# A change to a kernel

A Trainium2 kernel in raw Bass. Each change is traced through the code before it is run; then its result is given, and at the end why.

## The inputs

From the reference program:

~~~python
D_MODEL = 1024
BATCH = 1
SEQ = 256
DEPTH = 1
GRID_W = 64
CTX_LEN = 256
HEAD_DIM = 64
ATTN_HEADS = 8
ATTN_KV_HEADS = 2
GQA_GROUP = ATTN_HEADS // ATTN_KV_HEADS
RET_HEADS = 8
ATTN_WIDTH = ATTN_HEADS * HEAD_DIM
KV_WIDTH = ATTN_KV_HEADS * HEAD_DIM
RET_WIDTH = RET_HEADS * HEAD_DIM
MIX_WIDTH = ATTN_WIDTH + RET_WIDTH
IN_PROJ_WIDTH = ATTN_WIDTH + 2 * KV_WIDTH + 4 * RET_WIDTH
SPLITS = (ATTN_WIDTH, ATTN_WIDTH + KV_WIDTH, ATTN_WIDTH + 2 * KV_WIDTH,
          ATTN_WIDTH + 2 * KV_WIDTH + RET_WIDTH, ATTN_WIDTH + 2 * KV_WIDTH + 2 * RET_WIDTH,
          ATTN_WIDTH + 2 * KV_WIDTH + 3 * RET_WIDTH)
FFN_HIDDEN = -(-8 * D_MODEL // (3 * 256)) * 256
N_MOD = 6
QBLOCK = 128
RET_CHUNK = 128
ROPE_BASE = 10000.0
ATTN_SCALE = HEAD_DIM ** -0.5
EPS = 1e-6
D_MIX = D_MODEL
HGRN_W = D_MIX // 2
CONV_W = D_MIX - HGRN_W
HGRN_HEADS = 4
HGRN_DV = HGRN_W // HGRN_HEADS
HGRN_DK = 128
HGRN_F = HGRN_HEADS * HGRN_DK
CONV_GROUPS = 8
CONV_K = 3
CHUNK = 64
def setup_inputs(seed=0):
    out = dict(first_inputs(seed))
    for name, value in second_inputs(seed + 1).items():
        if name != "x":
            out[name + "_2"] = value
    return out
def setup_inputs(seed=0):
    import zlib
    import numpy as np
    out = dict(_drawn_inputs(seed))
    spreads = {}
    factors = {'g_post_mix': 2.733,
     'g_post_ffn': 2.841,
     'q_norm_g': 8.0,
     'k_norm_g': 8.0,
     'ffn1_norm_2': 5.902,
     'mix_norm_2': 2.919,
     'lb_param_2': 8.0,
     'hgrn_out_norm_2': 8.0,
     'xattn_norm_2': 8.0,
     'mem_norm_2': 8.0,
     'ffn2_norm_2': 24.046,
     'final_norm_2': 8.085}
    for name, (base, spread) in spreads.items():
        noise = np.random.default_rng([zlib.crc32(name.encode()), seed]).standard_normal(out[name].shape)
        drawn = base * np.exp(spread * noise) if base else spread * noise
        out[name] = __import__('jax').numpy.asarray(drawn.astype(out[name].dtype))
    for name, factor in factors.items():
        out[name] = (out[name] * factor).astype(out[name].dtype)
    return out
~~~

## The kernel

This version passes the check below. Parts that the changes do not touch are left out, as marked.

~~~python
from contextlib import ExitStack
import numpy as np
import concourse.bass as bass
from concourse import mybir
F32 = mybir.dt.float32
F32R = mybir.dt.float32r
I32 = mybir.dt.int32
ALU = mybir.AluOpType
ACT = mybir.ActivationFunctionType
AX = mybir.AxisListType
P = 128
T = 256
TB = T // P
D = 1024
# ... lines 15 to 21 left out
UP = FFN // 256
# ... lines 23 to 25 left out
EPS = 1e-6
# ... lines 27 to 31 left out
W_OUT = W_IN + 11
W_UP = [W_OUT + 4, 0, 0]
W_DN = [W_UP[0] + 2 * UP, 0, 0]
W_UP[1] = W_DN[0] + UP
# ... lines 36 to 40 left out
W_UP[2] = W_O + 4
# ... lines 42 to 86 left out
def shape_constants():
# ... lines 88 to 95 left out
    rows = lambda a: np.broadcast_to(a, (P, a.shape[-1]))
    ctx_dist = np.stack([T - 1 - i, T - 1 - (i + P), i, i + P], axis=1)
    inv = (10000.0 ** (-np.arange(HD // 4, dtype=np.float32) / (HD // 4))).astype(np.float32)
    row, col = np.floor(t / 64), t % 64
    ang = np.concatenate([row[:, None] * inv, col[:, None] * inv], axis=1).astype(np.float32)
    cos, sin = np.cos(ang), np.sin(ang)
    tiles = lambda a: a.reshape(TB, P, HD).transpose(1, 0, 2).reshape(P, TB * HD)
    first = np.concatenate([fwd, bwd, rows(t + 1), rows(T - t), ctx_dist,
# ... lines 104 to 129 left out
def plan_banks():
# ... lines 131 to 134 left out
    def ffn(f):
# ... lines 136 to 140 left out
        for tb in range(TB):
            for half in range(2):
                plan.streamed(("down", f, tb, half), tb * 2 + half)
# ... lines 144 to 148 left out
        for tb in range(TB):
# ... lines 150 to 156 left out
        for tile, bank in enumerate(banks):
# ... lines 158 to 182 left out
    for c in range(2):
        for tb in range(TB):
            plan.streamed(("mix_out", tb, c), tb * 2 + c)
    for q in range(4):
        plan.signalled(("gain_row", q), 4 + q % 2)
# ... lines 188 to 191 left out
    four_transposes("ffn1T")
# ... lines 193 to 196 left out
        for tb, bank in enumerate(banks):
# ... lines 198 to 218 left out
        for tb in range(TB):
# ... lines 220 to 222 left out
        for tb in range(TB):
# ... lines 224 to 226 left out
        for tb in range(TB):
# ... lines 228 to 230 left out
        for tb in range(TB):
# ... lines 232 to 234 left out
        for tb in range(TB):
# ... lines 236 to 239 left out
def two_blocks_kernel(nc, io):
# ... lines 241 to 244 left out
    def sem(name):
        if name not in named:
            named[name] = sems.enter_context(nc.semaphore(name))
        return named[name]
    with sems, stack:
        def sb(name, shape, dt=F32):
            return stack.enter_context(nc.sbuf_tensor(name, shape, dt))
        raw = sb("raw", [P, RING, UNIT])
        w_hi = sb("w_hi", [P, RING, UNIT], F32R)
        w_lo = sb("w_lo", [P, RING, UNIT], F32R)
        x = sb("x_res", [P, TB, D])
        hT_hi = sb("hT_hi", [P, KC, T], F32R)
        hT_lo = sb("hT_lo", [P, KC, T], F32R)
        xn = sb("xn", [P, TB, D])
        rows = sb("rows", [P, TB, D])
        memKT = sb("memKT", [P, KC, T])
        memV = sb("memV", [P, TB, D])
        fixed = sb("fixed", [P, 2 * P])
# ... lines 263 to 268 stand in the diff
        silu_c = sb("silu_c", [P, KC, 2])
        mod = sb("mod", [P, 48, 2])
        a_mix = sb("a_mix", [P, KC, 2])
        a_ffn = sb("a_ffn", [P, KC])
        gain_col = sb("gain_col", [P, 2, KC])
        shifted_T = sb("shifted_T", [P, 2, 2 * T])
        ident = fixed[:, 0:P]
        ones = fixed[:, P:2 * P]
        def col(name, a=0, b=None):
            lo, hi = COLS[name]
            return cols[:, lo + a:(lo + b if b is not None else hi)]
# ... lines 280 to 291 left out
        arena = sb("arena", [P, ARENA])
# ... lines 293 to 304 left out
        krT = xn[:].rearrange("p b d -> p (b d)").rearrange("p (h t) -> p h t", t=T)
        acc_a = carve(0, 2, 2, 512)
        const1 = carve(at, N_CONST1); at += N_CONST1
        vr = carve(at, 4, 512); ctx_in = carve(at, TB, D); at += 2048
        kava = carve(at, 4, 256); at += 1024
        staged = carve(at, 4, 512); mem_in = carve(at, TB, D)
# ... lines 311 to 313 left out
        krn = carve(at, TB, 512); y_mix = carve(at, TB, D); at += 1024
        qrn = carve(at, TB, 512); at += 1024
        qan = carve(at, TB, 512); at += 1024
        k_fb = carve(at, 2, TB, 512); mem_k = carve(at, TB, D)
# ... lines 318 to 324 left out
        ctx_decay = sb("ctx_decay", [P, 4, HEADS])
        lg_rows = sb("lg_rows", [P, 16])
        lg_pairs = sb("lg_pairs", [P, 8])
        head_ss = sb("head_ss", [P, 16])
        head_rms = sb("head_rms", [P, 16])
        head_rstd = sb("head_rstd", [P, 16])
        row_max = sb("row_max", [P, 16])
        row_sum = sb("row_sum", [P, 16])
        row_inv = sb("row_inv", [P, 16])
# ... lines 334 to 337 left out
        y_ffn = carve(2 * 2 * UP * T + 3 * TB * 256, TB, D)
# ... lines 339 to 350 left out
        head_row = rows[:, 1, 0:512]
# ... lines 352 to 354 left out
        qk_dec = [xn[:, b, :] for b in range(2)]
        mq = carve(0, TB, D)
# ... lines 357 to 359 left out
        bank = [stack.enter_context(nc.psum_tensor(f"bank{b}", [P, 512], F32)) for b in range(8)]
# ... lines 361 to 366 left out
        split_used = sem("split_used")
        def free(eng, name):
            b, k, _ = plan.of[name]
            if k:
                eng.wait_ge(bank_read[b], k)
            return bank[b]
        def filled(eng, name):
            b, _, s = plan.of[name]
            eng.wait_ge(bank_full[b], s + 1)
            return bank[b]
        def read_out(eng, name):
            b, k, _ = plan.of[name]
            eng.wait_ge(bank_read[b], k + 1)
        def bank_of(name):
            return bank[plan.of[name][0]]
        def full_sem(name):
            return bank_full[plan.of[name][0]]
        def read_sem(name):
            return bank_read[plan.of[name][0]]
        def raw_free(sp, u):
            kind, n = STREAM[u - RING]
            if kind == "w":
                sp.wait_ge(split_ready, n + 1)
            else:
                sp.wait_ge(mod_used, n + 1)
        acc_b = rows[:, 0, :].rearrange("p (a n) -> p a n", n=512)
        def heads_bc(ap, n, d):
# ... lines 394 to 401 stand in the diff
                return
            last = {"mix_out": W_OUT + 2, "mix2_out": W_OUT2 + 2, "mem_out": W_O + 1}
            step = {"mix_out": 1, "mix2_out": 1, "mem_out": 2}
            unit = W_DN[name[1]] + UP - 1 if name[0] == "down" else last[name[0]] + step[name[0]] * c
            eng.wait_ge(split_used, unit + 1)
        def x_added(name):
            return lambda eng: [read_out(eng, (*name, tb, c)) for tb in range(TB) for c in range(2)]
        shift_buf = lambda k: shifted_T[:, k % 2, :].rearrange("p (a t) -> p a t", t=T)
        block = stack.enter_context(nc.Block())
        @block.sync
        def _(sp):
# ... lines 413 to 436 left out
            for tb in range(TB):
                sp.wait_ge(sem("out_ready"), tb + 1)
                sp.dma_start(io["out"][tb], xn[:, tb, :]).then_inc(sem("stored"), 16)
# ... lines 440 to 453 left out
        def _(act):
            chained = [0]
            def chain(ins):
                chained[0] += 1
                ins.then_inc(sem("act_chain"), 1)
                act.wait_ge(sem("act_chain"), chained[0])
# ... lines 460 to 480 left out
            norms = [0]
            def norm_stats(src, ready):
                ready(act)
                n = norms[0]
                norms[0] += 1
                if n:
                    act.wait_ge(sem("norm_rstd"), n)
                act.activation(xn_junk[0], src[:, 0, :], ACT.Square, accum_out=ssq[:, 0:1]).then_inc(sem("norm_ss_a"), 1)
                act.wait_ge(sem("norm_ss_a"), n + 1)
                act.wait_ge(sem("norm_ss_v"), n + 1)
                act.activation(rms[:, :], ssq[:, :], ACT.Sqrt, scale=1.0 / D, bias=eps[:, 0:1]).then_inc(sem("norm_rms"), 1)
                act.wait_ge(sem("norm_rstd"), n + 1)
            xn_junk = [rows[:, 0, :]]
            def norm_scale(src, dst):
                act.activation(dst[:, 0, :], src[:, 0, :], ACT.Copy, scale=rstd[:, 0:1]).then_inc(sem("xn_a"), 1)
            def split_T(stage, gain=None, shifted=False, hi=hT_hi, n=4, qs=None, first=0):
                for q in qs or range(n):
# ... lines 498 to 506 left out
                    else:
                        act.activation(hi[:, 2 * q, :], b[:, 0:T], ACT.Copy, scale=gain[:, 2 * q:2 * q + 1])
                        act.activation(hi[:, 2 * q + 1, :], b[:, T:2 * T], ACT.Copy, scale=gain[:, 2 * q + 1:2 * q + 2])\
                            .then_inc(sem("T_hi"), 1)
            shifts = [0]
            def copy_out(name, dst, func=ACT.Copy, n=512, scale=1.0):
                act.activation(dst, bank_of(name)[:, 0:n], func, scale=scale).then_inc(read_sem(name), 1)
# ... lines 514 to 516 left out
            act.activation(silu_c[:].rearrange("p k c -> p (k c)"), col("cond"), ACT.Silu).then_inc(sem("silu_c"), 1)
            act.activation(lg_rows[:, :], col("decay_rows"), ACT.Exp).then_inc(sem("lg_exp"), 1)
            act.activation(lg_pairs[:, :], col("decay_pairs"), ACT.Exp).then_inc(sem("lg_exp"), 1)
            split_T("memT", col("mem_norm"))
            split_to(2)
            norm_stats(mem_in, lambda e: e.wait_ge(sem("mem_loaded"), 16))
            split_to(4)
            norm_stats(x, lambda e: e.wait_ge(sem("x_loaded"), 16))
            norm_scale(x, xn)
            act.wait_ge(sem("rstd_mem"), 1)
            for c in range(4):
# ... lines 528 to 531 left out
                for tb in range(TB):
                    dst = (mem_k if c < 2 else memV)[:, tb, (c % 2) * 512:(c % 2 + 1) * 512]
                    copy_out(("kv", c, tb), dst, scale=rstd_mem[:, tb:tb + 1])
                if c == 0:
                    norm_stats(ctx_in, lambda e: e.wait_ge(sem("ctx_loaded"), 16))
                    norm_scale(ctx_in, rows)
                if c == 2:
                    act.wait_ge(sem("lg_neg"), 2)
                    act.wait_ge(sem("const1_loaded"), 16)
                    for fb in range(2):
                        for jb in range(TB):
                            a = act.activation(ctx_decay[:, 2 * fb + jb, :], lg_rows[:, 8 * fb:8 * fb + 8], ACT.Exp,
                                               scale=c1("ctx_dist", 2 * fb + jb, 2 * fb + jb + 1))
                            a.then_inc(sem("ctx_decay"), 1)
            split_to(W_IN + 1)
            for q in range(4):
                b = filled(act, ("keyT", q))
                act.activation(memKT[:, 2 * q:2 * q + 2, :].rearrange("p a t -> p (a t)"), b[:, :], ACT.Copy)\
                    .then_inc(read_sem(("keyT", q)), 1)
# ... lines 551 to 554 left out
            for part, v, n in [("kr", 0, 2), ("vr", 2, 2), ("kava", 4, 1), ("qa", 5, 2), ("qr", 7, 2)]:
                split_to(W_IN + {"kr": 4, "vr": 5, "kava": 6, "qa": 8, "qr": 9}[part])
                used(W_IN + v + n - 1)
                if part == "kr":
                    for tile in range(4):
                        copy_out((part, tile), staged[:, tile, :])
                elif part == "vr":
                    for tile in range(4):
                        copy_out((part, tile), vr[:, tile, :])
                elif part == "kava":
                    for tile in range(4):
                        copy_out((part, tile), kava[:, tile, :], n=256)
                    act.wait_ge(sem("ka_ss"), 1)
                    act.activation(head_rms[:, 0:8], head_ss[:, 0:8], ACT.Sqrt, scale=1.0 / HD, bias=eps[:, 0:1])\
                        .then_inc(sem("ka_rms"), 1)
                elif part == "qr":
                    for tb in range(TB):
                        copy_out((part, tb), staged[:, 2 + tb, :])
                else:
                    act.wait_ge(sem("kr_done"), 1)
                    for tb in range(TB):
                        copy_out((part, tb), staged[:, tb, :])
                    act.wait_ge(sem("qa_ss"), 1)
                    act.activation(head_rms[:, :], head_ss[:, :], ACT.Sqrt, scale=1.0 / HD, bias=eps[:, 0:1])\
                        .then_inc(sem("qa_rms"), 1)
            for q in range(2):
                b = filled(act, ("krT", q))
                for e in range(2):
                    half = slice(64 * e, 64 * e + 64)
                    ins = act.activation(krT.rearrange("p (n e) t -> p n e t", e=2)[half, 2 * q:2 * q + 2, e, :],
                                         b[half, :].rearrange("p (n t) -> p n t", t=T), ACT.Copy)
                ins.then_inc(read_sem(("krT", q)), 1)
            b = filled(act, ("kaT", 0))
            for e in range(2):
                half = slice(64 * e, 64 * e + 64)
                ins = act.activation(kaT[half, e, :], b[half, :], ACT.Copy)
            ins.then_inc(read_sem(("kaT", 0)), 1)
            def queries_out(name, dst, qs=(0, 1)):
                for q in qs:
                    b = filled(act, (name, q))
                    act.activation(dst[:, 2 * q:2 * q + 2, :].rearrange("p a t -> p (a t)"), b[:, :], ACT.Copy)\
                        .then_inc(read_sem((name, q)), 1)
            queries_out("qaT", qaT)
            split_to(W_IN + 10)
            def attention_probs(s):
# ... lines 600 to 602 left out
                act.activation(probs[:, s % 2, :], bank_of(("scores", s))[:, :], ACT.Exp, scale=HD ** -0.5,
                               bias=row_max[:, s:s + 1], accum_out=row_sum[:, s:s + 1]).then_inc(read_sem(("scores", s)), 1)
# ... lines 605 to 609 left out
            def query_decays(r):
                if r:
                    act.wait_ge(sem("q_decayed"), r)
                act.activation(q_dec[:, 0, :], c1("from_start"), ACT.Exp, scale=lg_pairs[:, r // 2:r // 2 + 1])
                act.activation(q_dec[:, 1, :], c1("to_end"), ACT.Exp, scale=lg_pairs[:, 4 + r // 2:5 + r // 2])\
# ... lines 615 to 617 left out
            for s in range(2 * HEADS):
# ... lines 619 to 621 left out
                act.activation(probsT[:, s % 2, :], b[:, :], ACT.Copy).then_inc(read_sem(("probsT", s)), 1)
# ... lines 623 to 626 left out
                if s == GR_STEP:
                    act.wait_ge(sem("rope_done"), 6)
                    used(W_IN + 10)
                    for tb in range(TB):
                        copy_out(("gr", tb), silu_gr[:, tb, :])
# ... lines 632 to 639 left out
            for tb in range(TB):
                act.activation(hT_hi[:, 0:4, tb * P:(tb + 1) * P], bank_of(("att", tb))[:, :].rearrange("p (a t) -> p a t", t=P),
# ... lines 642 to 650 left out
            for tb in range(TB):
                act.wait_ge(sem("ret_centred"), tb + 1)
                act.activation(probs[:, tb, :], xn[:, tb, 512:1024], ACT.Square).then_inc(sem("ret_sq"), 1)
            act.wait_ge(sem("ret_var"), 1)
            act.activation(head_rms[:, :], head_ss[:, :], ACT.Sqrt, scale=1.0 / HD, bias=eps[:, 0:1])\
                .then_inc(sem("ret_rms"), 1)
            split_to(W_OUT + 4)
            split_T("mixT", n=2, first=4)
            for q in range(4):
# ... lines 660 to 674 stand in the diff
                def silu_gate(c, before):
                    act.wait_ge(split_used, before)
                    for tb in range(TB):
                        act.activation(gate[:, c % 3, tb, :], bank[(c % 3) * 2 + tb][:, 0:256], ACT.Silu,
                                       scale=rstd[:, tb:tb + 1] if f else 1.0)\
                            .then_inc(sem("gate_silu"), 1)
                g0 = plan.of[("gateT", f, 0)][2]
                def gate_hi(c, full, at):
                    act.wait_ge(bank_full[6], full)
                    act.activation(gT_hi[:, at, :] if isinstance(at, slice) else gT_hi[:, bass.ds(at, 2), :],
                                   bank[6][:, :].rearrange("p (a t) -> p a t", t=T), ACT.Copy).then_inc(sem("gateT_hi"), 1)
                split_to(up + RING)
                for c in range(2):
                    split_to(up + 2 * c + 5)
                    silu_gate(c, up + 2 * c + 2)
                    if c:
                        gate_hi(0, g0 + 1, slice(0, 2))
# ... lines 692 to 700 left out
                        c = 2 + j
                        silu_gate(c, i * 6 + (up + 2 * c + 2))
                        gate_hi(c - 1, i * 3 + (g0 + c), i * 6 + 2 * (c - 1))
                split[0] += 18
                split_to(dn + 1 + RING)
                gate_hi(UP - 1, g0 + UP, slice(2 * UP - 2, 2 * UP))
                split_to(dn + UP)
            def pre_norm(stage, ready, gain, following):
                split_to(following + 2)
# ... lines 710 to 722 stand in the diff
            used(W_DN[1] + UP - 1)
            for dst, src, name in [(const2, io["const2"], "const2_loaded"),
                                   (lb_p.rearrange("p a n -> p (a n)"), io["lb_param"].to_broadcast([P, D]), "lb_loaded"),
                                   (head_row, io["hgrn_out_norm"].to_broadcast([P, 512]), "head_row_loaded")]:
                act.dma_start(dst, src).then_inc(sem(name), 16)
            pre_norm("mix2T", x_added(("down", 1)), col("mix_norm"), W_IN2)
            act.wait_ge(sem("const2_loaded"), 16)
            act.activation(sums_r[:].rearrange("p l t -> p (l t)"), const2[:, 0:(LEVELS + 2) * P], ACT.Copy)\
# ... lines 731 to 734 left out
            def streamed_out(k, part, dst, func=ACT.Copy):
                split_to(W_IN2 + 2 * k + 2 + RING)
                used(W_IN2 + 2 * k + 1)
                for tb in range(TB):
                    copy_out((part, tb), dst[:, tb, :], func, scale=rstd[:, tb:tb + 1])
            def level_decays(level):
                for blk in range(TB):
# ... lines 742 to 744 left out
                    act.activation(qk_dec[level % 2][:, blk * 512:(blk + 1) * 512], b[:, :], ACT.Exp)\
                        .then_inc(read_sem(("decay", level, blk)), 1)
# ... lines 747 to 755 left out
            for q in range(2):
                b = filled(act, ("hqT", q))
                act.activation(hqT[:, q * 512:(q + 1) * 512], b[:, :], ACT.Copy, scale=P ** -0.5)\
                    .then_inc(read_sem(("hqT", q)), 1)
            for q in range(2):
                b = filled(act, ("hkT", q))
                act.activation(hkT[:, q * 512:(q + 1) * 512], b[:, :], ACT.Copy).then_inc(read_sem(("hkT", q)), 1)
            for step in range(8):
# ... lines 764 to 772 left out
                if step == LEVELS - 1:
                    for j in range(2):
                        b = filled(act, f"uT{j}")
                        act.activation(uT.rearrange("p (c t) -> p c t", t=T + 2)[:, 2 * j:2 * j + 2, 2:T + 2],
                                       b[:, :].rearrange("p (c t) -> p c t", t=T), ACT.Copy).then_inc(read_sem(f"uT{j}"), 1)
# ... lines 778 to 782 left out
            for blk in range(TB):
# ... lines 784 to 786 left out
                act.activation(hgrn_sq, b[:, :], ACT.Square).then_inc(sem("hgrn_sq"), 1)
            act.wait_ge(sem("hgrn_ss"), TB)
            act.activation(head_rms[:, 0:8], head_ss[:, 0:8], ACT.Sqrt, scale=1.0 / P, bias=eps[:, 0:1])\
                .then_inc(sem("hgrn_rms"), 1)
            split_T("mix2oT", n=2)
            pre_norm("xattT", x_added(("mix2_out",)), col("xattn_norm"), W_OUT2 + 4)
            split_to(W_Q + 4)
            for c in range(2):
                used(W_Q + 2 * c + 1)
                for tb in range(TB):
                    copy_out(("mq", tb, c), mq[:, tb, c * 512:(c + 1) * 512], scale=rstd[:, tb:tb + 1])
                for q in (2 * c, 2 * c + 1):
                    b = filled(act, ("mqT", q))
                    act.activation(mqT[:, 2 * q:2 * q + 2, :].rearrange("p a t -> p (a t)"), b[:, :], ACT.Copy)\
                        .then_inc(read_sem(("mqT", q)), 1)
            for h in range(MEM_HEADS):
                for tb in range(TB):
# ... lines 804 to 807 left out
                    act.activation(mprobs[:, tb, :], bank_of(("mscores", h, tb))[:, 0:T], ACT.Exp, scale=MEM_HD ** -0.5,
                                   bias=row_max[:, s:s + 1], accum_out=row_sum[:, s:s + 1])\
                        .then_inc(read_sem(("mscores", h, tb)), 1)
# ... lines 811 to 813 left out
                act.activation(mprobsT[:, h % 2, :], b[:, :], ACT.Copy).then_inc(read_sem(("mprobsT", h)), 1)
# ... lines 815 to 817 left out
            pre_norm("ffn2T", x_added(("mem_out",)), col("ffn2_norm"), W_O + 4)
            ffn(2)
            norm_stats(x, x_added(("down", 2)))
        @block.vector
        def _(dve):
            chained = [0]
            def chain(ins):
                chained[0] += 1
                ins.then_inc(sem("dve_chain"), 1)
                dve.wait_ge(sem("dve_chain"), chained[0])
            norms = [0]
            junk = [rows[:, 1, :]]
            def norm_stats(src, ready):
                ready(dve)
                n = norms[0]
                norms[0] += 1
                dve.tensor_tensor_reduce(out=junk[0], in0=src[:, 1, :], in1=src[:, 1, :], scale=1.0, scalar=0.0,
                                         op0=ALU.mult, op1=ALU.add, accum_out=ssq[:, 1:2]).then_inc(sem("norm_ss_v"), 1)
                dve.wait_ge(sem("norm_rms"), n + 1)
                dve.reciprocal(rstd[:, :], rms[:, :]).then_inc(sem("norm_rstd"), 1)
                dve.wait_ge(sem("norm_rstd"), n + 1)
            def norm_scale(src, dst):
                dve.tensor_scalar(dst[:, 1, :], src[:, 1, :], rstd[:, 1:2], None, ALU.mult).then_inc(sem("xn_v"), 1)
# ... lines 841 to 843 left out
            def shifted_T_parts(parts):
                def whole(name, shift, hi, lo):
# ... lines 846 to 850 left out
                    for e in range(2):
                        k = 2 * name[1] + e
                        ins = dve.tensor_scalar(buf[:, e, :], b[:, e * T:(e + 1) * T], a[:, k:k + 1], s[:, k:k + 1],
                                                ALU.mult, ALU.add)
# ... lines 855 to 857 left out
                def low(n, name, shift, hi, lo):
                    hi_seen[0] += 1
                    dve.wait_ge(sem("T_hi"), hi_seen[0])
                    k = slice(2 * name[1], 2 * name[1] + 2)
                    dve.tensor_tensor(lo[:, k, :], shift_buf(n), hi[:, k, :].bitcast(F32), ALU.subtract)\
                        .then_inc(read_sem(name), 1)
# ... lines 864 to 869 left out
            def split_T(stage, gain=None, shift=None, hi=hT_hi, lo=hT_lo, n=4, first=0):
# ... lines 871 to 873 left out
                for q in range(n):
# ... lines 875 to 877 left out
                    b = bank_of(name)
                    if gain is None:
                        k = slice(first + 2 * q, first + 2 * q + 2)
                        dve.tensor_tensor(lo[:, k, :], b[:, :].rearrange("p (a t) -> p a t", t=T),
                                          hi[:, k, :].bitcast(F32), ALU.subtract).then_inc(read_sem(name), 1)
                    else:
# ... lines 884 to 888 left out
                        ins.then_inc(read_sem(name), 1)
            ropes = [0]
            def rope(src, cos, sin, dst, n, scratch=(rope_a, rope_b)):
# ... lines 892 to 895 left out
                chain(dve.tensor_tensor(b[:, :, HD // 2:HD], v[:, :, 0:HD // 2], over_heads(sin[:, HD // 2:HD], n, HD // 2),
# ... lines 897 to 900 left out
                dve.tensor_tensor(dst, a, b, ALU.add).then_inc(sem("rope_done"), 1)
# ... lines 902 to 904 left out
            dve.memset(eps[:, :], EPS).then_inc(sem("eps_set"), 1)
# ... lines 906 to 908 left out
            norm_stats(mem_in, lambda e: e.wait_ge(sem("mem_loaded"), 16))
            dve.tensor_copy(rstd_mem[:, :], rstd[:, :]).then_inc(sem("rstd_mem"), 1)
# ... lines 911 to 937 left out
            norm_stats(x, lambda e: e.wait_ge(sem("x_loaded"), 16))
            norm_scale(x, xn)
            weigh_mod(2)
            norm_stats(ctx_in, lambda e: e.wait_ge(sem("ctx_loaded"), 16))
# ... lines 942 to 958 left out
            chain(dve.tensor_tensor(mod[:, 0:16, :], b[:, 0:32].rearrange("p (j c) -> p j c", c=2),
                                    heads_bc(col("b_mod", 0, 16), 16, 2), ALU.add))
            chain(dve.tensor_scalar(a_mix[:], mod[:, 8:16, :], 1.0, None, ALU.add))
            dve.tensor_tensor(a_mix[:], a_mix[:], heads_bc(col("g_pre_mix"), 8, 2), ALU.mult).then_inc(read_sem("mod_a"), 1)
# ... lines 963 to 973 left out
            for e in range(2):
                other = slice(64 * (1 - e), 64 * (1 - e) + 64)
# ... lines 976 to 990 left out
            chain(dve.tensor_tensor(sq, kava[:, :, 0:P], kava[:, :, 0:P], ALU.mult))
            dve.reduce_sum(head_ss[:, 0:8], rope_a.rearrange("p (h d) -> p h d", d=HD), AX.X).then_inc(sem("ka_ss"), 1)
            dve.wait_ge(sem("ka_rms"), 1)
            chain(dve.reciprocal(head_rstd[:, 0:8], head_rms[:, 0:8]))
# ... lines 995 to 997 left out
            chain(ins)
            for tile in range(2):
                dve.tensor_tensor(heads(ka_all[:, tile, :]), heads(kava[:, 2 + tile, 0:P]),
                                  over_heads(col("qk_gain", HD, 2 * HD), KV_HEADS, HD), ALU.mult)
                rope(kava[:, tile, 0:P], tables[:, 2, tile * HD:(tile + 1) * HD], tables[:, 3, tile * HD:(tile + 1) * HD],
                     heads(ka_all[:, 2 + tile, :]), KV_HEADS)
            for e in range(2):
                other = slice(64 * (1 - e), 64 * (1 - e) + 64)
# ... lines 1006 to 1008 left out
            for tb in range(TB):
                chain(dve.tensor_tensor(rope_a, staged[:, tb, :], staged[:, tb, :], ALU.mult))
                ins = dve.reduce_sum(head_ss[:, tb * 8:tb * 8 + 8], heads(rope_a), AX.X)
                if tb == 0:
                    chain(ins)
            ins.then_inc(sem("qa_ss"), 1)
            dve.wait_ge(sem("qa_rms"), 1)
            chain(dve.reciprocal(head_rstd[:, :], head_rms[:, :]))
# ... lines 1017 to 1019 left out
            chain(ins)
# ... lines 1021 to 1024 left out
            for e in range(2):
                half = slice(64 * e, 64 * e + 64)
                ins = dve.tensor_copy(state.rearrange("p a (n e) c -> p a n e c", e=2)[half, :, :, e, :],
                                      b[half, :].rearrange("p (a n c) -> p a n c", a=2, c=HD))
            ins.then_inc(read_sem("states"), 1)
            def decay_of(r):
                if r:
                    dve.wait_ge(sem("decay_mat"), r)
                chain(dve.tensor_scalar(decay_arg, c1("fwd_dist"), lg_rows[:, r:r + 1], None, ALU.mult))
                dve.scalar_tensor_tensor(out=decay_arg, in0=c1("bwd_dist"), scalar=lg_rows[:, 8 + r:9 + r], in1=decay_arg,
                                         op0=ALU.mult, op1=ALU.add).then_inc(sem("decay_arg"), 1)
            def negative_max(s, name, n, scale):
                b = filled(dve, name)
                chain(dve.reduce_max(row_max[:, s:s + 1], b[:, 0:n], AX.X))
                dve.tensor_scalar(row_max[:, s:s + 1], row_max[:, s:s + 1], -scale, None, ALU.mult).then_inc(sem("neg_max"), 1)
            def normalise(s):
                read_out(dve, ("scores", s))
                chain(dve.reciprocal(row_inv[:, s:s + 1], row_sum[:, s:s + 1]))
                dve.tensor_scalar(probs[:, s % 2, :], probs[:, s % 2, :], row_inv[:, s:s + 1], None, ALU.mult)\
                    .then_inc(sem("probs_ready"), 1)
            def mod_column(cs, name):
                b = bank_of(name)
                ins = dve.tensor_tensor(mod[:, 4 * cs[0]:4 * cs[-1] + 4, 0], b[:, 0:4 * len(cs)],
                                        col("b_mod", 4 * cs[0], 4 * cs[-1] + 4), ALU.add)
                ins.then_inc(read_sem(name), 1)
# ... lines 1050 to 1074 left out
            for r in range(HEADS):
# ... lines 1076 to 1085 left out
                chain(dve.tensor_tensor(m[:, P:2 * P], m[:, P:2 * P], ident, ALU.add))
# ... lines 1087 to 1093 left out
                ins.then_inc(read_sem(("ret_scores", r)), 1)
# ... lines 1095 to 1098 left out
                if r == 1:
                    for tb in range(TB):
                        hi_seen[0] += 1
                        dve.wait_ge(sem("T_hi"), hi_seen[0])
                        t = slice(tb * P, (tb + 1) * P)
                        dve.tensor_tensor(hT_lo[:, 0:4, t], bank_of(("att", tb))[:, :].rearrange("p (a t) -> p a t", t=P),
                                          hT_hi[:, 0:4, t].bitcast(F32), ALU.subtract).then_inc(read_sem(("att", tb)), 1)
# ... lines 1106 to 1110 left out
            for tb in range(TB):
                b = bank_of(("ret", tb))
                chain(dve.reduce_sum(row_max[:, tb * 8:tb * 8 + 8], heads(b[:, :]), AX.X))
                chain(dve.tensor_scalar(row_max[:, tb * 8:tb * 8 + 8], row_max[:, tb * 8:tb * 8 + 8], -1.0 / HD, None, ALU.mult))
                ins = dve.tensor_tensor(heads(xn[:, tb, 512:1024]), heads(b[:, :]),
                                        heads_bc(row_max[:, tb * 8:tb * 8 + 8], HEADS, HD), ALU.add)
# ... lines 1117 to 1122 left out
            chain(dve.reciprocal(head_rstd[:, :], head_rms[:, :]))
            for tb in range(TB):
                v = xn[:, tb, 512:1024]
                chain(dve.tensor_tensor(heads(v), heads(v), heads_bc(head_rstd[:, tb * 8:tb * 8 + 8], HEADS, HD), ALU.mult))
                dve.wait_ge(sem("silu_gr"), 1)
                dve.tensor_tensor(v, v, silu_gr[:, tb, :], ALU.mult).then_inc(read_sem(("ret", tb)), 1)
            split_T("mixT", n=2, first=4)
            late_column(N_MOD // 2 - 1)
            dve.tensor_tensor(gain_col[:, 0, :], mod[:, 16:24, 0], col("g_post_mix"), ALU.mult)
            chain(dve.tensor_tensor(gain_col[:, 1, :], mod[:, 40:48, 0], col("g_post_ffn"), ALU.mult))
            for g in range(2):
                dve.tensor_tensor(gain_diag[g].rearrange("p (k t) -> p k t", t=P), over_heads(ident, KC, P),
                                  heads_bc(gain_col[:, g, :], KC, P), ALU.mult).then_inc(sem("gain_diag"), 1)
# ... lines 1136 to 1157 stand in the diff
                norm_stats(x, ready)
            def add_to_x(name, scale=None):
                for c in range(2):
                    product_done(dve, name, c)
                    for tb in range(TB):
                        key = (*name, tb, c)
                        xs = x[:, tb, c * 512:(c + 1) * 512]
                        dve.scalar_tensor_tensor(out=xs, in0=bank_of(key)[:, :], scalar=1.0 if scale is None else scale,
                                                 in1=xs, op0=ALU.mult, op1=ALU.add).then_inc(read_sem(key), 1)
            def ffn(f):
                silu0 = 2 * UP * f
                def gated(c, silus):
                    for tb in range(TB):
# ... lines 1171 to 1173 left out
                        dve.scalar_tensor_tensor(out=g, in0=bank[b][:, 256:512], scalar=rstd[:, tb:tb + 1] if f else 1.0,
                                                 in1=g, op0=ALU.mult, op1=ALU.mult).then_inc(bank_read[b], 1)
                def gate_lo(his, at):
                    dve.wait_ge(sem("gateT_hi"), his)
                    s = at if isinstance(at, slice) else bass.ds(at, 2)
                    dve.tensor_tensor(gT_lo[:, s, :], bank[6][:, :].rearrange("p (a t) -> p a t", t=T),
                                      gT_hi[:, s, :].bitcast(F32), ALU.subtract).then_inc(bank_read[6], 1)
                gated(0, silu0)
                gated(1, silu0 + 2)
                gate_lo(UP * f + 1, slice(0, 2))
                with dve.Fori(0, 3) as i:
                    for j in range(3):
                        c = 2 + j
                        gated(c, i * 6 + (silu0 + 2 * c))
# ... lines 1188 to 1199 stand in the diff
            dve.wait_ge(sem("lb_loaded"), 16)
            chain(dve.tensor_tensor(lb, lb_p[:, 0, :], lb_p[:, 1, :], ALU.max))
            dve.tensor_tensor(lb_p[:], lb_p[:], over_heads(lb, 2, 512), ALU.subtract).then_inc(sem("lb_diff"), 1)
            dve.wait_ge(sem("lb_exp"), 1)
            chain(dve.tensor_tensor(lb, lb_p[:, 0, :], lb_p[:, 1, :], ALU.add))
            chain(dve.reciprocal(lb, lb))
            chain(dve.tensor_tensor(lb, lb, lb_p[:, 0, :], ALU.mult))
            chain(dve.tensor_scalar(one_lb, lb, -1.0, 1.0, ALU.mult, ALU.add))
            chain(dve.memset(scT, 0.0))
            read_out(dve, ("zf", 1))
            chain(dve.tensor_tensor(fgate[:], fgate[:], over_heads(one_lb, TB, 512), ALU.mult))
            chain(dve.tensor_tensor(fgate[:], fgate[:], over_heads(lb, TB, 512), ALU.add))
            dve.tensor_scalar(hk[:], fgate[:], -1.0, 1.0, ALU.mult, ALU.add).then_inc(sem("fgate"), 1)
# ... lines 1213 to 1216 left out
            def keep_pairs(level, name):
                for blk in range(TB):
                    b = filled(dve, (*name, blk))
                    dve.copy_predicated(sc(blk), mask(level + 1), b[:, :].rearrange("p (h t) -> p h t", t=P))\
                        .then_inc(read_sem((*name, blk)), 1)
# ... lines 1222 to 1235 left out
            def convolution():
# ... lines 1237 to 1241 left out
                taps = lambda c, j: col("conv_w", 3 * c + j, 3 * c + j + 1)
                for c in range(4):
                    ins = dve.tensor_scalar(conv[:, c, :], u3[:, c, 2:T + 2], taps(c, 2), None, ALU.mult)
                chain(ins)
                for j in (1, 0):
                    for c in range(4):
                        ins = dve.scalar_tensor_tensor(out=conv[:, c, :], in0=u3[:, c, j:T + j], scalar=taps(c, j),
                                                       in1=conv[:, c, :], op0=ALU.mult, op1=ALU.add)
                    chain(ins)
            def gated_convolution():
                for j in range(2):
                    b = filled(dve, f"bT{j}")
                    dve.tensor_tensor(conv[:, 2 * j:2 * j + 2, :], conv[:, 2 * j:2 * j + 2, :],
                                      b[:, :].rearrange("p (c t) -> p c t", t=T), ALU.mult).then_inc(read_sem(f"bT{j}"), 1)
            for level in range(LEVELS + 1):
# ... lines 1257 to 1265 left out
                if level == 4:
                    dve.wait_ge(split_used, W_IN2 + 10)
                    read_out(dve, ("zc", 1))
                    for tb in range(TB):
                        dve.scalar_tensor_tensor(out=zc_sb[:, tb, :], in0=bank_of(("zu", tb))[:, :], scalar=rstd[:, tb:tb + 1],
                                                 in1=zc_sb[:, tb, :], op0=ALU.mult, op1=ALU.mult).then_inc(read_sem(("zu", tb)), 1)
            b = filled(dve, "cross")
            dve.tensor_copy(crossT, b[:, :]).then_inc(read_sem("cross"), 1)
# ... lines 1274 to 1279 left out
            chain(dve.tensor_tensor(silu_zg[:], silu_zg[:], over_heads(head_row, TB, 512), ALU.mult))
# ... lines 1281 to 1285 left out
            chain(dve.reciprocal(head_rstd[:, 0:8], head_rms[:, 0:8]))
            for blk in range(TB):
                b = bank_of(("hgrn", blk))
                v = xn[:, blk, 0:512]
                dve.tensor_tensor(v.rearrange("p (h d) -> p h d", d=P), b[:, :].rearrange("p (h d) -> p h d", d=P),
                                  heads_bc(head_rstd[:, 4 * blk:4 * blk + 4], 4, P), ALU.mult)\
                    .then_inc(read_sem(("hgrn", blk)), 1)
# ... lines 1293 to 1296 left out
            pre_norm("xattT", x_added(("mix2_out",)), col("xattn_norm"))
# ... lines 1298 to 1302 left out
            chain(dve.reciprocal(row_inv[:, 0:8], row_sum[:, 0:8]))
            inv = row_inv[:, 0:8].rearrange("p (h b) -> p h b", b=TB)
            for h2 in range(2):
                dve.wait_ge(sem("matt_step"), 2 * h2 + 2)
                for tb in range(TB):
                    b = bank_of(("matt", h2, tb))
                    dve.tensor_tensor(xn[:, tb, h2 * 512:(h2 + 1) * 512].rearrange("p (h d) -> p h d", d=MEM_HD),
                                      b[:, :].rearrange("p (h d) -> p h d", d=MEM_HD),
                                      heads_bc(inv[:, 2 * h2:2 * h2 + 2, tb], 2, MEM_HD), ALU.mult)\
                        .then_inc(read_sem(("matt", h2, tb)), 1)
            split_T("mattT")
            add_to_x(("mem_out",))
            pre_norm("ffn2T", x_added(("mem_out",)), col("ffn2_norm"))
            ffn(2)
            add_to_x(("down", 2), 0.5)
            norm_stats(x, x_added(("down", 2)))
            dve.wait_ge(sem("final_loaded"), 16)
            for tb in range(TB):
                dve.scalar_tensor_tensor(out=xn[:, tb, :], in0=x[:, tb, :], scalar=rstd[:, tb:tb + 1], in1=rows[:, 0, :],
                                         op0=ALU.mult, op1=ALU.mult).then_inc(sem("out_ready"), 1)
        @block.tensor
        def _(pe):
# ... lines 1325 to 1328 left out
            def unit(v, ready, tiles, ks, n, first, last, slot=None):
                pe.wait_ge(split_ready, ready)
                s = v % RING
                for hi, lo, tb, out in tiles:
                    for e, k in enumerate(ks):
                        t = slice(tb * P, (tb + 1) * P)
                        w = slice(e * n, (e + 1) * n)
# ... lines 1336 to 1355 left out
            def transpose_x(stage, ready):
                for q in range(4):
                    if q % 2 == 0:
                        ready(q // 2)
                    transposes(stage, x, qs=[q])
            def added(name):
                return lambda c: [read_out(pe, (*name, tb, c)) for tb in range(TB)]
# ... lines 1363 to 1370 left out
            def mod_columns(name, c, accs, col0=0):
                b = bank_of(name)
# ... lines 1373 to 1481 left out
            def input_unit(j):
                part, e = "gr", (j - 9) % 2
                outs = [(free(pe, (part, tb)) if e == 0 else bank_of((part, tb))) for tb in range(TB)]
# ... lines 1485 to 1513 left out
            def mix_out(half, c):
                v = W_OUT + 2 * half + c
                outs = [(free(pe, ("mix_out", tb, c)) if half == 0 else bank_of(("mix_out", tb, c))) for tb in range(TB)]
# ... lines 1517 to 1521 left out
            for r in range(HEADS):
                if r + 1 < HEADS:
                    retention_scores(r + 1)
                if r == 4:
                    mix_out(0, 0)
# ... lines 1527 to 1529 left out
            mix_out(0, 1)
# ... lines 1531 to 1533 left out
            for q in range(2):
                b = free(pe, ("mixT", q))
                for e in range(2):
                    for tb in range(TB):
                        k = 4 + 2 * q + e
                        ins = pe.transpose(b[:, e * T + tb * P:e * T + (tb + 1) * P], xn[:, tb, k * P:(k + 1) * P], ident)
# ... lines 1540 to 1542 left out
            mix_out(1, 0)
            for q in range(4):
                if q % 2 == 0:
                    pe.wait_ge(sem("gain_diag"), q // 2 + 1)
                b = free(pe, ("gain_row", q))
                pe.matmul(b[:, :], ones, gain_diag[q // 2][:, (q % 2) * 512:(q % 2 + 1) * 512], start=True, stop=True)\
                    .then_inc(full_sem(("gain_row", q)), 1)
            mix_out(1, 1)
            def ffn(f, stage):
                up, dn = W_UP[f], W_DN[f]
# ... lines 1553 to 1581 left out
                def down(k):
# ... lines 1583 to 1588 left out
                    for n, (tb, e, half) in enumerate(order):
                        t = slice(tb * P, (tb + 1) * P)
                        o = free(pe, ("down", f, tb, half)) if k == 0 and e == 0 else bank_of(("down", f, tb, half))
                        w = slice(e * D + half * 512, e * D + half * 512 + 512)
                        ins = three(o[:, :], gT_hi[:, 2 * k + e, t], gT_lo[:, 2 * k + e, t], w_hi[:, s, w], w_lo[:, s, w],
                                    k == 0 and e == 0, k == UP - 1 and e == 1)
                        if k == UP - 1 and n == 3:
                            ins.then_inc(sem("down_half"), 1)
                    ins.then_inc(split_used, 1)
                down(0)
                gate_T(UP - 1, [n + 1 for n in fills(UP - 1)], g0 + UP - 1)
                for k in range(1, UP):
# ... lines 1601 to 1607 stand in the diff
            z(0, "zf")
            z(1, "zq")
            z(2, "zi")
            read_out(pe, ("zq", 1))
            pe.wait_ge(sem("fgate"), 1)
            for name, src in (("hqT", hq), ("hkT", hk)):
                for blk in range(TB):
                    b = free(pe, (name, blk))
                    for h in range(HG_HEADS):
# ... lines 1617 to 1657 left out
            for blk in range(TB):
                b = free(pe, ("diag", blk))
                for h in range(HG_HEADS):
                    s = slice(blk * 512 + h * P, blk * 512 + (h + 1) * P)
# ... lines 1662 to 1684 left out
            for blk in range(TB):
                b = free(pe, ("hgrn", blk))
                for h in range(HG_HEADS):
                    d = slice(h * P, (h + 1) * P)
# ... lines 1689 to 1694 left out
            def mix2_out(half, c):
                v = W_OUT2 + 2 * (1 - half) + c
                outs = [(free(pe, ("mix2_out", tb, c)) if half == 1 else bank_of(("mix2_out", tb, c))) for tb in range(TB)]
# ... lines 1698 to 1702 left out
            transposes("mix2oT", xn, 2)
# ... lines 1704 to 1707 left out
            transpose_x("xattT", added(("mix2_out",)))
# ... lines 1709 to 1755 left out
            transposes("mattT", xn)
            for c in range(2):
                project(W_O + 2 * c, [("mem_out", tb, c) for tb in range(TB)], ready=input_ready("mattT") if c == 0 else None)
            transpose_x("ffn2T", added(("mem_out",)))
            ffn(2, "ffn2T")
def lay_out(a):
# ... lines 1762 to 1766 left out
    def swiglu(gate, up, down):
# ... lines 1768 to 1770 left out
        return out + [down[r:r + 256].reshape(2, P, D).transpose(1, 0, 2).reshape(P, UNIT) for r in range(0, FFN, 256)]
# ... lines 1772 to 1777 left out
    w_out = np.concatenate([w_out[:512].reshape(KV_HEADS, GROUP, HD, D).transpose(1, 0, 2, 3).reshape(512, D), w_out[512:]])
    w += [halves(w_out[:, c:c + 512])[h] for h in range(2) for c in range(0, D, 512)]
# ... lines 1780 to 1788 left out
    col = lambda v: v.reshape(-1, P).T
# ... lines 1790 to 1824 left out
~~~

## The check

Each version is built for the chip and then run in the instruction-level simulator with its race detector on. The run must end, and the outputs must be finite and agree with the reference within bounds. A version can fail by a data race, a semaphore race, a deadlock, NaN or inf, wrong values, a read of memory that it has not written, or a refusal by the build. The simulator fills memory that was never written with NaN and refuses most reads of bytes that still belong to an earlier tile.

## Change 1, to the kernel above

~~~diff
--- before.py
+++ after.py
@@ -263,6 +263,8 @@
         cols = sb("cols", [P, N_COLS])
         eps = sb("eps", [P, 1])
         ssq = sb("ssq", [P, 2])
+        half_ss = sb("half_ss", [P, 2, TB])
+        half_mean = sb("half_mean", [P, TB])
         rms = sb("rms", [P, 2])
         rstd = sb("rstd", [P, 2])
         rstd_mem = sb("rstd_mem", [P, 2])
@@ -394,8 +396,6 @@
             return ap.unsqueeze(2).to_broadcast([P, n, d])
         def over_heads(ap, n, d):
             return ap.unsqueeze(1).to_broadcast([P, n, d])
-        def x_ready(n):
-            return lambda eng: eng.wait_ge(sem("x_ready"), n)
         def product_done(eng, name, c):
             if name[0] == "down" and c == 0:
                 eng.wait_ge(sem("down_half"), name[1] + 1)
@@ -660,15 +660,24 @@
                 b = filled(act, ("gain_row", q))
                 act.activation(rows[:, q // 2, (q % 2) * 512:(q % 2 + 1) * 512], b[:, :], ACT.Copy)\
                     .then_inc(read_sem(("gain_row", q)), 1)
-            def post_norm(y, name):
+            def post_norm(name):
+                n = norms[0]
+                norms[0] += 1
                 for c in range(2):
                     product_done(act, name, c)
-                    copy_out((*name, 0, c), y[:, 0, c * 512:(c + 1) * 512])
-                read_out(act, (*name, 0, 0))
-                read_out(act, (*name, 0, 1))
-                norm_stats(y, lambda e: None)
+                    for tb in range(TB):
+                        ins = act.activation(xn_junk[0][:, 0:512], bank_of((*name, tb, c))[:, :], ACT.Square,
+                                             accum_out=half_ss[:, c, tb:tb + 1])
+                    ins.then_inc(sem("norm_ss_a" if c else "half_ss_ready"), 1)
+                act.wait_ge(sem("norm_ss_a"), n + 1)
+                act.wait_ge(sem("norm_ss_v"), n + 1)
+                for tb in range(TB):
+                    ins = act.activation(rms[:, tb:tb + 1], half_ss[:, 1, tb:tb + 1], ACT.Sqrt, scale=1.0 / D,
+                                         bias=half_mean[:, tb:tb + 1])
+                ins.then_inc(sem("norm_rms"), 1)
+                act.wait_ge(sem("norm_rstd"), n + 1)
             xn_junk[0] = xn[:, 0, :]
-            post_norm(y_mix, ("mix_out",))
+            post_norm(("mix_out",))
             split_to(W_OUT + 4 + RING)
             def ffn(f):
                 up, dn = W_UP[f], W_DN[f]
@@ -710,13 +719,13 @@
                 split_T(stage, gain)
                 norm_stats(x, ready)
                 split_to(following + 3)
-            norm_stats(x, x_ready(2))
+            norm_stats(x, x_added(("mix_out",)))
             norm_scale(x, xn)
             split_T("ffn0T", shifted=True)
             ffn(0)
             split_to(W_UP[1] + 2)
-            post_norm(y_ffn, ("down", 0))
-            pre_norm("ffn1T", x_ready(4), col("ffn1_norm"), W_UP[1])
+            post_norm(("down", 0))
+            pre_norm("ffn1T", x_added(("down", 0)), col("ffn1_norm"), W_UP[1])
             act.dma_start(rows[:, 0, :], io["final_norm"].to_broadcast([P, D])).then_inc(sem("final_loaded"), 16)
             ffn(1)
             split_to(W_IN2 + 2)
@@ -1136,22 +1145,28 @@
             chain(dve.tensor_scalar(a_ffn[:, :], mod[:, 32:40, 0], 1.0, None, ALU.add))
             chain(dve.tensor_tensor(a_ffn[:, :], a_ffn[:, :], col("g_pre_ffn"), ALU.mult))
             def post_norm(y, name, g):
+                n = norms[0]
+                norms[0] += 1
+                read_out(dve, ("gain_row", 2 * g + 1))
                 for c in range(2):
                     product_done(dve, name, c)
-                    dve.tensor_copy(y[:, 1, c * 512:(c + 1) * 512], bank_of((*name, 1, c))[:, :])\
-                        .then_inc(read_sem((*name, 1, c)), 1)
-                read_out(dve, (*name, 1, 0))
-                read_out(dve, (*name, 1, 1))
-                norm_stats(y, lambda e: None)
+                    for tb in range(TB):
+                        d = slice(c * 512, (c + 1) * 512)
+                        ins = dve.tensor_tensor(y[:, tb, d], bank_of((*name, tb, c))[:, :], rows[:, g, d], ALU.mult)
+                    if c == 0:
+                        dve.wait_ge(sem("half_ss_ready"), g + 1)
+                        dve.tensor_scalar(half_mean[:, :], half_ss[:, 0, :], 1.0 / D, EPS, ALU.mult, ALU.add)\
+                            .then_inc(sem("norm_ss_v"), 1)
+                ins.then_inc(sem("y_gained"), 1)
+                dve.wait_ge(sem("norm_rms"), n + 1)
+                dve.reciprocal(rstd[:, :], rms[:, :]).then_inc(sem("norm_rstd"), 1)
+                dve.wait_ge(sem("norm_rstd"), n + 1)
+                dve.wait_ge(sem("y_gained"), g + 1)
                 for c in range(2):
-                    d = slice(c * 512, (c + 1) * 512)
                     for tb in range(TB):
-                        ins = dve.scalar_tensor_tensor(out=y[:, tb, d], in0=y[:, tb, d], scalar=rstd[:, tb:tb + 1],
-                                                       in1=rows[:, g, d], op0=ALU.mult, op1=ALU.mult)
-                    chain(ins)
-                    for tb in range(TB):
-                        ins = dve.tensor_tensor(x[:, tb, d], x[:, tb, d], y[:, tb, d], ALU.add)
-                    ins.then_inc(sem("x_ready"), 1)
+                        xs = x[:, tb, c * 512:(c + 1) * 512]
+                        dve.scalar_tensor_tensor(out=xs, in0=y[:, tb, c * 512:(c + 1) * 512], scalar=rstd[:, tb:tb + 1],
+                                                 in1=xs, op0=ALU.mult, op1=ALU.add).then_inc(read_sem((*name, tb, c)), 1)
             junk[0] = xn[:, 1, :]
             def pre_norm(stage, ready, gain):
                 split_T(stage, gain)
@@ -1188,12 +1203,12 @@
                         gate_lo(i * 3 + (UP * f + c), i * 6 + 2 * (c - 1))
                 gate_lo(UP * (f + 1), slice(2 * UP - 2, 2 * UP))
             post_norm(y_mix, ("mix_out",), 0)
-            norm_stats(x, x_ready(2))
+            norm_stats(x, x_added(("mix_out",)))
             norm_scale(x, xn)
             split_T("ffn0T", shift=(a_ffn, mod[:, 24:32, 0]))
             ffn(0)
             post_norm(y_ffn, ("down", 0), 1)
-            pre_norm("ffn1T", x_ready(4), col("ffn1_norm"))
+            pre_norm("ffn1T", x_added(("down", 0)), col("ffn1_norm"))
             ffn(1)
             add_to_x(("down", 1), 0.5)
             pre_norm("mix2T", x_added(("down", 1)), col("mix_norm"))
@@ -1601,7 +1616,7 @@
                     down(k)
             transpose_input("ffn0T", xn)
             ffn(0, "ffn0T")
-            transpose_x("ffn1T", lambda c: x_ready(3 + c)(pe))
+            transpose_x("ffn1T", added(("down", 0)))
             ffn(1, "ffn1T")
             transpose_x("mix2T", added(("down", 1)))
             z = lambda k, part: project(W_IN2 + 2 * k, [(part, 0), (part, 1)], ready=input_ready("mix2T") if k == 0 else None)
~~~

### Trace

1. Hunks in order.
- Setup: new SBUF tensors `half_ss` [P, 2, TB] and `half_mean` [P, TB].
- `x_ready` helper is removed.
- ACT `post_norm` loses its copies to `y`. It squares all four product banks from PSUM into `xn_junk[0][:, 0:512]`, increments `half_ss_ready` and `norm_ss_a`, then takes square roots into `rms`.
- ACT callers use `x_added` in place of `x_ready`.
- DVE `post_norm` multiplies the four banks by `rows[:, g, d]` into `y`, forms `half_mean`, then updates `x` and increments `read_sem`.
- DVE callers use `x_added`.
- PE `transpose_x("ffn1T")` uses `added(("down", 0))`.

2. Are the `bank_read` counts kept? Before, key (name, 0, c) was counted by ACT `copy_out` and key (name, 1, c) by a DVE copy, one each. Now the final loop on DVE runs c=0 tb=0, c=0 tb=1, c=1 tb=0, c=1 tb=1, with `.then_inc(read_sem((*name, tb, c)), 1)`. That is one each over four keys. For mix_out, `plan.streamed(("mix_out", tb, c), tb * 2 + c)` gives banks 0, 2, 1, 3, so every bank gets exactly one increment and later `free` thresholds stand.

3. Can PE overwrite a bank before ACT has squared it? The increment follows `dve.wait_ge(sem("norm_rms"), n + 1)`. ACT's rms comes after `act.wait_ge(sem("norm_ss_a"), n + 1)`, whose increment sits on the last Square. The squares are done before the bank is released.

4. Is there a cycle of waits? ACT at c=0 waits only for the product, squares and increments `half_ss_ready` to 1. DVE at c=0 waits for the product, multiplies, waits for `half_ss_ready` 1, and increments `norm_ss_v`. ACT at c=1 does not wait for DVE; afterwards it needs `norm_ss_a` n+1 and `norm_ss_v` n+1, both supplied. Then come rms, `norm_rstd`, and the x update. At g=1 `half_ss_ready` reaches 2 and `y_gained` 2. Both engines advance `norms` once per call, so n agrees. `read_out(dve, ("gain_row", 2 * g + 1))` needs the copies of q=1 and q=3, which ACT issues before its `post_norm`. Every wait has a source.

5. Arithmetic: `half_mean` = ss0/D + EPS, and rms = sqrt(ss1/D + half_mean), which is the full mean square plus EPS. x gains (bank times gain) times rstd, the same product in another order. `half_ss[:, c, tb:tb + 1]` is written for all four pairs before it is read: c=0 behind `half_ss_ready`, c=1 behind `norm_ss_a`. The values are right.

6. Who writes `rows[:, g, :]` before DVE reads it? ACT writes `rows[:, q // 2, ...]` for q=0..3. For g=0, q=0 and q=1 fill row 0, and the wait is on q=1. ScalarE is a strict FIFO and q=0 precedes q=1. The old code reached the rows only after its norm; the new explicit wait covers the earlier read. The `final_norm` DMA into row 0 is issued by ACT after pre_norm, long after the g=0 read, and the g=1 read uses row 1.

7. Does the earlier junk write into `xn[:, 0, 0:512]` hit a live reader? It follows `product_done(act, name, 0)`. For mix_out that is unit `W_OUT + 2`, and `mix_out(1, 0)` is issued by PE after the retention loop and after the mixT transposes, so PE's reads of `xn` and its alias `krT` come earlier on that queue. For down, `down_half` is increment 1 at k=UP-1, n=3, well after the ffn0T transposes. No reader remains. Successive Squares overwrite one junk region with no wait between them. They sit on one in-order queue and nobody reads the region, so no value depends on it; whether the detector objects to that write pair is not shown.

8. `y[:, 0, :]` is now written by DVE rather than ACT. Could an old ACT access of that arena region be open? At g=0 DVE has waited for ACT's gain_row copies and for PE's product. At g=1 the c=0 write comes at the same point as the old write of `y[:, 1, 0:512]`; `y_ffn` starts at offset 2*2*UP*T + 3*TB*256, which is past a gT pair and gate block of that size. The lines fixing those carvings are left out; the printed offsets show no overlap.

9. x consumers: `x_added` makes ACT and DVE wait on all four counts, and PE waits with `added` for both tb of column half c. transpose_x at q=0,1 takes columns 0:512 and at q=2,3 the rest, matching c=0 and c=1. DVE's same-engine reads of `rstd` and `y` are behind waits on `norm_rstd` and `y_gained`.

10. Operand rules: each new VectorE op has one PSUM input, and the other is SBUF. The ScalarE bias `half_mean[:, tb:tb + 1]` is a [P, 1] operand. Both are legal.

11. What keeps ACT and DVE apart on the product banks? ACT: `act.activation(xn_junk[0][:, 0:512], bank_of((*name, tb, c))[:, :], ACT.Square, ...)`. DVE: `dve.tensor_tensor(y[:, tb, d], bank_of((*name, tb, c))[:, :], rows[:, g, d], ALU.mult)`. First trip, c=0: both engines wait for the same `split_used` value W_OUT+3, then both take bank 0 (tb=0), then bank 2 (tb=1), on all 128 partitions. DVE's wait on `half_ss_ready` stands after its two multiplies, so it guards neither. At c=1 DVE has waited for ACT's c=0 squares, yet both again wait for the same count, W_OUT+4, and read banks 1 and 3 with no order. At g=1, `down_half` releases both in the same way.

12. Does reading alone matter? The Trainium skill's PSUM page says that ScalarE and VectorE on one bank and quadrant at once raise `PSUM_COLLISION`, read against read included, and that colliding reads mostly return wrong data. The old code avoided this here: ACT copied tb=0 (banks 0 and 1) and DVE tb=1 (banks 2 and 3). Other printed shared banks are ordered: att is read by ACT, then by DVE after `T_hi`, and hgrn's Square precedes DVE's read through `hgrn_rms`. The new pair has no such edge.

13. Weighing: counts, waits, arithmetic and lifetimes hold. The one fault found is the unordered ScalarE and VectorE access to banks 0 and 2, then 1 and 3, first met in `post_norm(("mix_out",))`. Both engines are released by one semaphore value, so overlap is likely. One remaining doubt is whether the simulator's detector counts two reads as a bank conflict. The forecast is a PSUM bank conflict.

Verdict before the run: it fails with a data race (chance of passing: 42 in 100).

### Result

The version failed with a data race.

~~~text
PsumBankConflict: PSUM bank conflict (core 0): Activation READ(bank0) and the earlier DVE READ(bank0) both use PSUM bank 0, partitions 0-31, and nothing orders them: the earlier instruction is DVE instruction #386 and engine Activation is only synchronized with DVE instructions through #383.
Prior Instruction I-2166 : DVE TensorTensor wait:S[split_used]>=22 out=[dt.float32@arena_set+10756:[[18440, 128], [1, 512]]] in=[dt.float32@bank0_set:[[512, 128], [1, 512]], dt.float32@rows_set:[[2048, 128], [1, 512]]] op=AluOpType.mult 
Current Instruction I-610 : ACT Activation wait:S[split_used]>=22 out=[dt.float32@xn_set:[[2048, 128], [1, 512]], dt.float32@half_ss_set:[[4, 128], [1, 1]]] in=[dt.float32@bank0_set:[[512, 128], [1, 512]], 0, 1, 0] func=ActivationFunctionType.Square 
~~~

## Trying a fix

Step 11 found it: DVE #386 (I-2166) and ACT's Square (I-610) both wait only for split_used 22, ACT knowing DVE through #383. Squares must precede the multiplies at both c. The patch also removes step 7's undecided junk overlap.

~~~diff
--- before.py
+++ after.py
@@ -666,6 +666,8 @@
                 for c in range(2):
                     product_done(act, name, c)
+                    if c:
+                        act.wait_ge(sem("half_ss_ready"), 2 if name[0] == "down" else 1)
                     for tb in range(TB):
-                        ins = act.activation(xn_junk[0][:, 0:512], bank_of((*name, tb, c))[:, :], ACT.Square,
+                        ins = act.activation(xn_junk[0][:, tb * 512:(tb + 1) * 512], bank_of((*name, tb, c))[:, :], ACT.Square,
                                              accum_out=half_ss[:, c, tb:tb + 1])
                     ins.then_inc(sem("norm_ss_a" if c else "half_ss_ready"), 1)
@@ -1151,9 +1153,12 @@
                 for c in range(2):
                     product_done(dve, name, c)
+                    if c == 0:
+                        dve.wait_ge(sem("half_ss_ready"), g + 1)
+                    else:
+                        dve.wait_ge(sem("norm_ss_a"), n + 1)
                     for tb in range(TB):
                         d = slice(c * 512, (c + 1) * 512)
                         ins = dve.tensor_tensor(y[:, tb, d], bank_of((*name, tb, c))[:, :], rows[:, g, d], ALU.mult)
                     if c == 0:
-                        dve.wait_ge(sem("half_ss_ready"), g + 1)
                         dve.tensor_scalar(half_mean[:, :], half_ss[:, 0, :], 1.0 / D, EPS, ALU.mult, ALU.add)\
                             .then_inc(sem("norm_ss_v"), 1)
~~~

Each DVE multiply now follows both Squares on its banks, in both post_norm calls. ACT posts half_ss_ready and norm_ss_a without waiting for DVE, so no cycle arises, and no increment is added. The Squares of one c write separate halves of xn[:, 0, :], and c=1 waits for c=0. Columns 512:1024 were last read by PE transposes issued before the products. The left-out lines and later accesses remain the risk; a pass is likely. Chance of passing: 85 in 100.

The patched version passed the check.

The run confirms that ordering the Squares before the multiplies clears the fault; the patched version was not run on a chip. It is a cure, and both `post_norm` calls are ordered. "Squares must precede" is too strong: either order would do. "Before the products" fails for `mix_out(0, c)`; `mix_out(1, 0)` follows the transposes. Overlap on one column half is given up, and tile 0's multiply also waits for tile 1's Square, more than needed. The junk hunks were not tested alone.

## Why change 1 failed

The deciding rule is in the Trainium skill's PSUM page: two engines on one bank and quadrant at the same time collide, reads against reads included. Before the change each engine took its own tile's banks, so no semaphore between them was needed. By that page an actual overlap on a chip raises `PSUM_COLLISION` and mostly returns wrong data. That was not run.

The trace in hindsight. The forecast was right. Step 11 decided it, and its `W_OUT+3` agrees with the printed 22 if W_OUT is 19. Step 12 supplied the rule and what had protected the old code. Step 10 is false in one detail, without effect on the verdict: only the multiplies by `rows[:, g, d]` have a PSUM input, while the `half_mean` op and the `x` update read SBUF alone, so each new VectorE op has at most one. The result settles step 13's doubt whether the detector counts two reads. Step 7's doubt about repeated Squares into one junk region stays open, since the patched version gives the two Squares of a column half separate parts of `xn` and puts a wait before the second half. Step 8 rested partly on left-out carvings. The pairs on banks 2, 1 and 3, and those of the `down` call, are likely faults of the same kind; the message names only bank 0, and the patched version orders them all.

To carry over. When a change makes two different engines read or write the same PSUM bank and quadrant, as here ScalarE and VectorE do after reading separate tiles, look for a semaphore chain that orders the one access against the other, on every bank that both touch. A shared wait for the producer orders neither reader against the other.
